# A change to a kernel

A Trainium2 kernel in raw Bass. Each change is traced through the code before it is run; then its result is given, and at the end why.

## The inputs

From the reference program:

~~~python
D_MODEL = 1024
BATCH = 1
SEQ = 1024
DEPTH = 1
DEC_BATCH = 8
DEC_SEQ = 4
PAST_LEN = 2048
PAGE_SIZE = 128
MLA_HEADS = 8
QK_NOPE_DIM = 64
QK_ROPE_DIM = 32
QK_HEAD_DIM = QK_NOPE_DIM + QK_ROPE_DIM
V_HEAD_DIM = 64
Q_LORA = 384
KV_LORA = 256
MLA_WIDTH = MLA_HEADS * V_HEAD_DIM
ROPE_THETA = 10000.0
SM_SCALE = QK_HEAD_DIM ** -0.5
Q_BLOCK = 128
POOL_WINDOWS = (2, 4, 8, 16)
POOL_GROUPS = len(POOL_WINDOWS)
POOL_WIDTH = D_MODEL // 2
POOL_GROUP_DIM = POOL_WIDTH // POOL_GROUPS
POOL_STATE = max(POOL_WINDOWS) - 1
MIX_WIDTH = MLA_WIDTH + POOL_WIDTH
IN_WIDTH = Q_LORA + KV_LORA + QK_ROPE_DIM + POOL_WIDTH
PEER_HEADS = 8
N_KEYS = 128
N_EXPERTS = N_KEYS * N_KEYS
PEER_TOPK = 16
PEER_KEY_DIM = 256
PEER_HALF = PEER_KEY_DIM // 2
PEER_BLOCK = 128
EPS = 1e-6
kernel_name = "hybrid_mla_pool_peer_step"
_drawn_inputs = setup_inputs
def setup_inputs(seed: int = 0) -> dict:
    key = jax.random.key(seed)
    ks = jax.random.split(key, 32)
    f32 = jnp.float32
    n_pages = PAST_LEN // PAGE_SIZE
    used = DEC_BATCH * n_pages
    n_phys = used + max(used // 4, 1)
    def nrm(k, shape, scale):
        return jax.random.normal(k, shape, f32) * scale
    def gain(k, n):
        return 1.0 + 0.05 * jax.random.normal(k, (n,), f32)
    page_table = jax.random.permutation(ks[5], n_phys)[:used].reshape(DEC_BATCH, n_pages).astype(jnp.int32)
    return {
        'x_prompt': nrm(ks[0], (BATCH, SEQ, D_MODEL), 1.0),
        'x_sample': nrm(ks[1], (DEC_BATCH, DEC_SEQ, D_MODEL), 1.0),
        'cache_kv_latent': nrm(ks[2], (n_phys, PAGE_SIZE, KV_LORA), 1.0),
        'cache_k_rope': nrm(ks[3], (n_phys, PAGE_SIZE, QK_ROPE_DIM), 1.0),
        'state_pool': nrm(ks[4], (DEC_BATCH, POOL_STATE, POOL_WIDTH), 1.0),
        'page_table': page_table,
        'g_attn': gain(ks[6], D_MODEL),
        'w_in': nrm(ks[7], (D_MODEL, IN_WIDTH), D_MODEL ** -0.5),
        'g_q_lat': gain(ks[8], Q_LORA),
        'w_q_up': nrm(ks[9], (Q_LORA, MLA_HEADS * QK_HEAD_DIM), Q_LORA ** -0.5),
        'g_kv_lat': gain(ks[10], KV_LORA),
        'g_q_nope': gain(ks[11], QK_NOPE_DIM),
        'g_q_rope': gain(ks[12], QK_ROPE_DIM // 2),
        'g_k_nope': gain(ks[13], QK_NOPE_DIM),
        'g_k_rope': gain(ks[14], QK_ROPE_DIM // 2),
        'w_uk': nrm(ks[15], (KV_LORA, MLA_HEADS, QK_NOPE_DIM), KV_LORA ** -0.5),
        'w_uv': nrm(ks[16], (KV_LORA, MLA_HEADS, V_HEAD_DIM), KV_LORA ** -0.5),
        'w_pool': nrm(ks[17], (POOL_GROUPS, POOL_GROUP_DIM, POOL_GROUP_DIM), POOL_GROUP_DIM ** -0.5),
        'pool_scale': gain(ks[18], POOL_WIDTH),
        'w_o': nrm(ks[19], (MIX_WIDTH, D_MODEL), MIX_WIDTH ** -0.5),
        'g_ffn': gain(ks[20], D_MODEL),
        'w_pq': nrm(ks[21], (D_MODEL, PEER_HEADS * PEER_KEY_DIM), D_MODEL ** -0.5),
        'peer_keys': nrm(ks[22], (PEER_HEADS, 2, N_KEYS, PEER_HALF), PEER_HALF ** -0.5),
        'peer_u': nrm(ks[23], (N_EXPERTS, D_MODEL), D_MODEL ** -0.5),
        'peer_v': nrm(ks[24], (N_EXPERTS, D_MODEL), 0.5),
    }
def setup_inputs(seed=0):
    import zlib
    import numpy as np
    out = dict(_drawn_inputs(seed))
    spreads = {}
    factors = {'g_q_lat': 4.287,
     'g_q_nope': 3.82,
     'g_q_rope': 6.869,
     'g_k_nope': 4.545,
     'g_k_rope': 5.041}
    for name, (base, spread) in spreads.items():
        noise = np.random.default_rng([zlib.crc32(name.encode()), seed]).standard_normal(out[name].shape)
        drawn = base * np.exp(spread * noise) if base else spread * noise
        out[name] = __import__('jax').numpy.asarray(drawn.astype(out[name].dtype))
    for name, factor in factors.items():
        out[name] = (out[name] * factor).astype(out[name].dtype)
    return out
~~~

## The kernel

This version passes the check below. Parts that the changes do not touch are left out, as marked.

~~~python
from contextlib import ExitStack
import numpy as np
import concourse.bass as bass
from concourse import mybir
F32 = mybir.dt.float32
F32R = mybir.dt.float32r
U32 = mybir.dt.uint32
I32 = mybir.dt.int32
ALU = mybir.AluOpType
ACT = mybir.ActivationFunctionType
AX = mybir.AxisListType.X
P = 128
D = 1024
KD = D // P
SEQ = 1024
DEC_B, DEC_S = 8, 4
NS = DEC_B * DEC_S
NT = SEQ + NS
TILES = SEQ // P + 1
PT_TILES = SEQ // P
NPAD = TILES * P
PAST = 2048
PAGES = PAST // P
H = 8
NOPE, ROPE, VD = 64, 32, 64
HD = NOPE + ROPE
HALF = ROPE // 2
QL, KVL = 384, 256
QT, CT = QL // P, KVL // P
PW = 512
G4 = 4
WINDOWS = (2, 4, 8, 16)
PSTATE = 15
IN_W = QL + KVL + ROPE + PW
EPS = 1e-6
SM = HD ** -0.5
NK = 128
# ... lines 38 to 44 stand in the diff
NB = 2
TD = DT // NB
GT = 68
GB = DT // GT
PICKS = H * TOPK
RING_G = 5
NEG = -3.0e38
def with_sems(nc, ctx, names, tag=""):
    sems = {n: nc.alloc_semaphore(tag + n) for n in names.split()}
    def release():
        nc.clear_and_free_semaphores(list(sems.values()))
        nc.all_engine_barrier()
    ctx.callback(release)
    return sems
def after(eng, sem, value):
    if isinstance(value, int) and value <= 0:
        return
    eng.wait_ge(sem, value)
class Gather:
    def __init__(self, nc, ctx, a):
        def sb(name, shape, dt=F32):
            return ctx.enter_context(nc.sbuf_tensor(name, shape, dt))
        self.tables = {"u": a["u_rows"], "v": a["v"].rearrange("i j d -> (i j) d")}
        self.got = [sb(f"x_got{k}", [P, D]) for k in range(RING_G)]
        self.y = [sb(f"x_y{g}", [P, D]) for g in range(TA)]
        self.hidden = sb("x_hidden", [P, TG, PICKS])
        self.gate = sb("x_gate", [P, TG, PICKS])
        self.expert = sb("x_expert", [P, TG, PICKS], U32)
        names = " ".join(f"x_got{k}" for k in range(RING_G))
        self.s = with_sems(nc, ctx, names + " x_used x_gelu x_zero x_w")
        self.order = []
        self.fetched = self.stepped = 0
        self.last = {}
        self.ready = 0
        self.planned = 0
    def plan(self, count):
        self.planned = min(self.planned + count, len(self.order))
        return self.planned + RING_G
    def fetch(self, pool, through):
        s = self.s
        for n in range(self.fetched, min(through, len(self.order))):
            phase, g, k = self.order[n]
            after(pool, s["x_used"], n - RING_G + 1)
            pool.indirect_dma_start(
                out=self.got[n % RING_G][:], out_offset=None, in_=self.tables[phase],
                in_offset=bass.IndirectOffsetOnAxis(ap=self.expert[:, g, k:k + 1], axis=0),
            ).then_inc(s[f"x_got{n % RING_G}"], 16)
            self.fetched = n + 1
    def step(self, dve, count=1):
        s = self.s
        for n in range(self.stepped, min(self.stepped + count, len(self.order))):
            phase, g, k = self.order[n]
            row = self.got[n % RING_G]
            dve.wait_ge(s[f"x_got{n % RING_G}"], 16 * (n // RING_G) + 16)
            if phase == "u":
                dve.scalar_tensor_tensor(out=row[:], in0=row[:], scalar=1.0, in1=self.y[g][:], op0=ALU.mult,
                                         op1=ALU.mult, accum_out=self.hidden[:, g, k:k + 1]).then_inc(s["x_used"], 1)
            else:
                if k:
                    dve.wait_ge(s["x_used"], self.last[g] + 1)
                else:
                    self.weights(dve, g)
                dve.scalar_tensor_tensor(out=self.y[g][:], in0=row[:], scalar=self.hidden[:, g, k:k + 1],
                                         in1=self.y[g][:], op0=ALU.mult, op1=ALU.add).then_inc(s["x_used"], 1)
            self.last[g] = n
            self.stepped = n + 1
    def gelu(self, act, g):
        last = max(n for n, (phase, tile, k) in enumerate(self.order) if phase == "u" and tile == g)
        act.wait_ge(self.s["x_used"], last + 1)
        act.activation(self.hidden[:, g, :], self.hidden[:, g, :], ACT.Gelu).then_inc(self.s["x_gelu"], 1)
    def weights(self, dve, g):
        s = self.s
        dve.wait_ge(s["x_gelu"], g + 1)
        dve.wait_ge(s["x_used"], self.last[g] + 1)
        dve.memset(self.y[g][:], 0.0).then_inc(s["x_zero"], 1)
        dve.tensor_tensor(self.hidden[:, g, :], self.hidden[:, g, :], self.gate[:, g, :], ALU.mult).then_inc(s["x_w"], 1)
        self.ready += 1
        dve.wait_ge(s["x_w"], self.ready)
        dve.wait_ge(s["x_zero"], self.ready)
def mixer_front(nc, a, t0, t1, qk_out, vall, kept, gather, steps):
    with ExitStack() as ctx:
# ... lines 126 to 132 left out
        w_uk, w_uv, ident = kept["w_uk"], kept["w_uv"], kept["ident"]
# ... lines 134 to 175 left out
        def _(sp):
# ... lines 177 to 198 left out
            if t0 == 0:
                sp.dma_start(kept["table"][:], a["page_table"].rearrange("b p -> (b p)").unsqueeze(0)
                             ).then_inc(s["f_kept"], 16)
                sp.dma_start(kept["g_k"][:], a["g_k_col"]).then_inc(s["f_kept"], 16)
                sp.dma_start(kept["newmask"][:], a["newmask"]).then_inc(s["f_kept"], 16)
# ... lines 204 to 218 left out
        def _(pe):
# ... lines 220 to 233 left out
            def rest(t, ahead):
# ... lines 235 to 257 left out
                for half, n in ((0, "f_tr0"), (1, "f_tr1")):
                    for i in range(H):
                        b = (5, 6, 7, 3)[2 * half + i // 4]
                        mm = pe.transpose(banks[b][0:HD, (i % 4) * P:(i % 4 + 1) * P], qk[:, half * H + i, :],
# ... lines 262 to 328 left out
        def _(dve):
# ... lines 330 to 339 left out
            def project(t):
# ... lines 341 to 344 left out
                gather.step(dve, steps[0])
# ... lines 346 to 348 left out
            def rest(t, ahead):
                rc = rope_c[:, t:t + 1, :]
                rs = rope_s[:, t:t + 1, :]
                gather.step(dve, steps[1])
# ... lines 353 to 372 left out
                gather.step(dve, steps[2])
                dve.wait_ge(s["f_kv"], t + 1)
                if t0 + t < PT_TILES:
                    dve.tensor_copy(vall[:, t0 + t:t0 + t + 1, :], banks[4][:, :].unsqueeze(1)).then_inc(s["f_vev"], 1)
# ... lines 377 to 401 left out
def prompt_attention(nc, a, t0, t1, qT, kT, vall, gather, steps):
    with ExitStack() as ctx:
# ... lines 404 to 432 left out
        def heads(eng, start, finish, row_end, finish_first=False):
            def step(head, following):
# ... lines 435 to 439 left out
            for n, head in enumerate(every):
                step(head, every[n + 1] if n + 1 < len(every) else None)
# ... lines 442 to 455 left out
        def _(pe):
            pe.wait_ge(s["a_in"], 32)
            def start(i, h, e):
                n, L = number(i, h), (i + 1) * P
                after(pe, s["a_exp"], n - 1)
                for c in range(0, L, 512):
                    w = min(512, L - c)
                    mm = pe.matmul(score[e][:, c:c + w], qT[0:HD, h, (i - t0) * P:(i - t0 + 1) * P], kT[0:HD, h, c:c + w],
                                   start=True, stop=True)
                mm.then_inc(s["a_s"], 1)
            def finish(i, h, e):
# ... lines 467 to 479 left out
                for k in range(i + 1):
                    if k % 4 == 0:
                        pe.wait_ge(s["a_pt"], batch_number(i, h, k // 4) + 1)
                    mm = pe.matmul(out[e], probT[e][:, k, :], vall[:, k, h * VD:(h + 1) * VD], start=k == 0,
# ... lines 484 to 515 left out
        def _(dve):
# ... lines 517 to 527 left out
            def finish(i, h, e):
                n = number(i, h)
                gather.step(dve, steps.get(i, 0))
# ... lines 531 to 538 left out
def sample_attention(nc, a, qk_s, kept, gather, steps, gelus):
    SQ = DEC_S * H
    with ExitStack() as ctx:
        def sb(name, shape, dt=F32):
            return ctx.enter_context(nc.sbuf_tensor(name, shape, dt))
        ident, w_uk, w_uv, g_k, newmask, table = (
            kept[n] for n in ("ident", "w_uk", "w_uv", "g_k", "newmask", "table"))
# ... lines 546 to 550 left out
        page = [sb(f"d_page{e}", [P, PAGES, KVL + ROPE]) for e in range(2)]
        latent_rows = [sb(f"d_latent{e}", [P, PAGES, KVL]) for e in range(2)]
        krT = [sb(f"d_krT{e}", [ROPE, PAGES, P]) for e in range(2)]
# ... lines 554 to 556 left out
        krsq = sb("d_krsq", [P, PAGES, ROPE])
        krss = sb("d_krss", [P, PAGES])
        kss2 = [sb(f"d_kss{e}", [P, PAGES, H]) for e in range(2)]
        s_all2 = [sb(f"d_s{e}", [P, PAGES + 1, SQ]) for e in range(2)]
# ... lines 561 to 566 left out
        pT = sb("d_pT", [P, PAGES + 1, SQ])
# ... lines 568 to 588 left out
        def sequences(eng, begin, pages, tail, unrolled=False):
# ... lines 590 to 592 left out
            def pair(m):
# ... lines 594 to 596 left out
            if unrolled:
                for m in range(DEC_B // 2 - 1):
                    pair(m)
            else:
                with eng.Fori(0, DEC_B // 2 - 1) as m:
                    pair(m)
            one(DEC_B - 1, 1, DEC_B // 2, tail(DEC_B - 2, 0, DEC_B // 2))
            for step in tail(DEC_B - 1, 1, DEC_B // 2).values():
                step()
        @block.sync
        def _(sp):
            def each_page(b):
                for p in range(PAGES):
                    yield p, sp.value_load(table[0:1, bass.ds(b * PAGES + p, 1)], min_val=0, max_val=n_phys - 1)
# ... lines 611 to 640 left out
        def _(pe):
# ... lines 642 to 649 left out
            def pages(b, e, n, tail):
                cols = bass.ds(b * DEC_S, DEC_S)
                for p in range(PAGES):
                    if p == 0:
                        pe.wait_ge(first_in[e], 32 * FIRST * n)
                    elif p == FIRST:
                        pe.wait_ge(rest_in[e], 32 * (PAGES - FIRST) * n)
                    after(pe, s["d_sq"], b * PAGES + p - 1)
                    after(pe, s["d_sev"], b * PAGES + p - 1)
# ... lines 659 to 667 left out
                    if p == 0:
                        pe.wait_ge(s["d_knew"], b + 1)
                        after(pe, s["d_smask"], b)
                        for h in range(H):
                            mm = pe.matmul(new[0:DEC_S, h * DEC_S:(h + 1) * DEC_S], k_new[:, h, :],
                                           qk_s[0:HD, h, bass.ds(b * DEC_S, DEC_S)], start=True, stop=True)
# ... lines 674 to 676 left out
            def tail(t, e, n):
# ... lines 678 to 689 left out
                def turn_rest():
# ... lines 691 to 693 left out
                    pe.transpose(new[0:SQ, 2 * SQ:2 * SQ + DEC_S], s_all[0:DEC_S, PAGES, :],
                                 ident[0:DEC_S, 0:DEC_S]).then_inc(s["d_tr"], 1)
                def probs():
                    pe.wait_ge(s["d_exp"], t + 1)
                    for p in range(PAGES):
# ... lines 699 to 703 left out
                def latent():
                    pe.wait_ge(latent_in[e], 16 * (PAGES + 1) * n)
                    pe.wait_ge(s["d_pt"], 2 * t + 2)
                    for p in range(PAGES):
                        pe.matmul(lat[0:SQ, 0:KVL], pT[:, p, :], latent_rows[e][:, p, :], start=p == 0, stop=False)
                    pe.matmul(lat[0:SQ, 0:KVL], pT[0:DEC_S, PAGES, :], c_now[e][:], start=False,
# ... lines 710 to 729 left out
        def _(act):
# ... lines 731 to 737 left out
            def pages(b, e, n, tail):
                for p in range(PAGES):
                    if p == ROTARY:
                        act.wait_ge(first_in[e], 32 * FIRST * n)
                        act.wait_ge(rest_in[e], 32 * (PAGES - FIRST) * n)
# ... lines 743 to 747 left out
                    act.wait_ge(s["d_mm"], b * PAGES + p + 1)
                    after(act, s["d_red"], b * PAGES + p - 1)
# ... lines 750 to 753 left out
            def tail(t, e, n):
# ... lines 755 to 774 left out
                def probs():
                    act.wait_ge(s["d_lat"], t)
                    act.wait_ge(s["d_ptr"], 2 * t + 1)
                    act.activation(pT[:, 0:PAGES, :], misc[0][:, :].rearrange("p (k t) -> p k t", t=SQ),
                                   ACT.Copy).then_inc(s["d_pt"], 1)
                    act.wait_ge(s["d_ptr"], 2 * t + 2)
                    act.activation(pT[0:DEC_S, PAGES, :], misc[1][0:DEC_S, 0:SQ], ACT.Copy).then_inc(s["d_pt"], 1)
# ... lines 782 to 795 left out
        def _(dve):
            dve.memset(eps[:], EPS).then_inc(s["d_eps"], 1)
            dve.tensor_scalar(qg[:], qk_s[0:NOPE, 0:H, 0:NS], g_k[0:NOPE, :], None, ALU.mult).then_inc(s["d_qg"], 1)
            dve.tensor_scalar(qr[:], qk_s[NOPE:HD, 0:H, 0:NS], g_k[NOPE:HD, :], None,
                              ALU.mult).then_inc(s["d_qg"], 1)
            def begin(b):
                after(dve, s["d_new"], b)
                dve.tensor_copy(k_new[:], qk_s[0:HD, H:2 * H, bass.ds(b * DEC_S, DEC_S)]).then_inc(s["d_knew"], 1)
                after(dve, s["d_tr"], 5 * (b - 1))
            def pages(b, e, n, tail):
                kss, s_all = kss2[e], s_all2[e]
                for p in range(PAGES):
# ... lines 808 to 813 left out
                    dve.wait_ge(s["d_mm"], b * PAGES + p + 1)
                    dve.tensor_copy(s_all[:, p, :], st[p % 2][:, 0:SQ]).then_inc(s["d_sev"], 1)
                    gather.step(dve, steps[p])
                    dve.wait_ge(s["d_sq"], b * PAGES + p + 1)
                    dve.tensor_reduce(kss[:, p, :], sq[p % 2][:].rearrange("p (h n) -> p h n", n=NOPE), AX,
                                      ALU.add).then_inc(s["d_red"], 1)
                dve.wait_ge(s["d_red"], (b + 1) * PAGES)
                dve.wait_ge(s["d_krss"], b + 1)
                dve.tensor_tensor(kss[:], kss[:], krss[:].unsqueeze(2).to_broadcast((P, PAGES, H)),
                                  ALU.add).then_inc(s["d_ks1"], 1)
                dve.wait_ge(s["d_new"], b + 1)
                dve.tensor_tensor(s_all[0:DEC_S, PAGES, :].rearrange("p (h t) -> p h t", t=DEC_S),
# ... lines 826 to 830 left out
                dve.wait_ge(s["d_sev"], (b + 1) * PAGES)
                sv = s_all[:, 0:PAGES, :].rearrange("p k (h t) -> p (k h) t", t=DEC_S)
                dve.tensor_tensor(sv, sv, kss[:].rearrange("p k h -> p (k h)").unsqueeze(2)
                                  .to_broadcast((P, PAGES * H, DEC_S)), ALU.mult).then_inc(s["d_s1"], 1)
# ... lines 835 to 852 left out
def mixer_out(nc, a, t0, t1, part, gather, steps, gelus):
    with ExitStack() as ctx:
# ... lines 855 to 883 left out
        def tiles(eng, pool, rest):
            def kind(t):
                return (0, None) if t == 0 else (3, 4) if t == PT_TILES else (1, 2)
# ... lines 887 to 891 left out
        def valid(t):
            return NS if t0 + t == PT_TILES else P
        def load_rows(eng, t):
            at = t0 + t
            eng.dma_start(rows_now[:], a["pin_d"][at * P:at * P + P, :]).then_inc(s["o_rows_in"], 16)
            older = a["pin_d"][at * P - P:at * P, :] if 0 < at < PT_TILES else a["state"]
# ... lines 898 to 1004 left out
        def _(dve):
# ... lines 1006 to 1012 left out
            def rest(t, ahead):
                gather.step(dve, steps[0])
# ... lines 1015 to 1024 left out
                gather.step(dve, steps[1])
# ... lines 1026 to 1034 left out
def router(nc, a, t0, t1, queries_of, picks, gather, g0, g1):
    with ExitStack() as ctx:
        tag = f"t{t0}"
        T = t1 - t0
        WIDE = T * P
# ... lines 1040 to 1050 left out
        qT = [sb(f"r_qT{e}", [P, WIDE]) for e in range(2)]
# ... lines 1052 to 1102 left out
        def _(pe):
# ... lines 1104 to 1116 left out
            def score(j, e):
                pe.wait_ge(s["r_qev"], QB * j + QB)
                after(pe, s["r_sev"], BANKS * j)
                for t in range(T):
                    mm = pe.matmul(s_b[t // 4][:, (t % 4) * NK:(t % 4 + 1) * NK], qT[e][:, t * P:(t + 1) * P],
# ... lines 1122 to 1143 left out
        def _(act):
# ... lines 1145 to 1148 left out
            def query(j, e, b):
# ... lines 1150 to 1152 left out
                act.activation(qT[e][:, at:at + n], q_b[(QB * e + b) % 2][:, 0:n],
                               ACT.Copy).then_inc(s["r_qev"], 1)
            def score(m, e, half):
                act.wait_ge(s["r_s"], 2 * m + half + 1)
                after(act, s["c_fi2"], m - 1)
                for c in range(BANKS):
                    n = min(4, T - 4 * c)
                    act.activation(scores[e][:, 4 * c:4 * c + n, half, :],
# ... lines 1161 to 1187 left out
        def _(pool):
# ... lines 1189 to 1199 left out
            def tail(m, e):
                def pick():
                    for k in range(2):
# ... lines 1203 to 1206 left out
                        for step, n in enumerate((8, 4, 2, 1)):
                            pool.wait_ge(s["c_pk"], PICK * (2 * m + k) + step + 1)
# ... lines 1209 to 1214 left out
        def _(dve):
            dve.memset(pad[:], 0.0).then_inc(s["c_pad"], 1)
            if FULL < WIDE:
                for e in range(2):
                    dve.memset(qT[e][:, FULL:WIDE], 0.0).then_inc(s["r_zero"], 1)
# ... lines 1220 to 1368 left out
def experts(nc, a, h2_dense, y, gather, late):
# ... lines 1370 to 1374 left out
    with ExitStack() as ctx:
# ... lines 1376 to 1523 left out
        def _(dve):
# ... lines 1525 to 1534 left out
            def weigh(j, slot, free, row_step):
                g, half = j // 4 % 2, j % 4
                dve.wait_ge(g_in[g], 16 * (j // 8) + 16)
                after(dve, s["e_y"], free)
                for b in range(NB):
                    dve.wait_ge(s["e_gelu"], NB * j + b + 1)
                    w3 = lambda x: x.rearrange("p (b t) -> p b t", t=GT)
                    dve.tensor_tensor(w3(wf[b][:]), w3(wf[b][:]), gate[g][:, GBB * b:GBB * (b + 1), half, :],
                                      ALU.mult).then_inc(s["e_wf"], 1)
                    row_step(b)
                    dve.wait_ge(s["e_wh"], NB * j + b + 1)
                    cols = slice(b * TD, (b + 1) * TD)
                    dve.tensor_tensor(wl[slot][:, cols], wf[b][:], wh[slot][:, cols].bitcast(F32),
                                      ALU.subtract).then_inc(s["e_wl"], 1)
            def add(m, first, row_step):
                n = 0
                for k in range(KD):
                    for b in range(NB):
                        dve.wait_ge(s["e_y"], YB * m + n + 1)
                        after(dve, s["e_yadd"], YB * m)
                        cols = slice(b * TD, (b + 1) * TD)
                        if first:
                            dve.tensor_copy(y[:, k, cols], y_b[n % YBANKS][:, 0:TD]).then_inc(s["e_yadd"], 1)
                        else:
                            dve.tensor_tensor(y[:, k, cols], y_b[n % YBANKS][:, 0:TD], y[:, k, cols],
                                              ALU.add).then_inc(s["e_yadd"], 1)
                        row_step(n)
                        n += 1
            def row_steps(slot):
                gather.step(dve, steps_through(slot + 1) - steps_through(slot))
            def body(i, last):
                for c in range(1, 9):
                    if not last or c < 7:
                        split_u(8 * i + c + 1, (c + 1) % 2)
                    h, q = divmod(c - 1, 4)
                    if q in (0, 2):
                        split_v(2 * i + h, q // 2)
                    at = SLOTS * (2 * i + h) + NB * q
                    if not last or c < 8:
                        weigh(8 * i + c, SLOT[c], YB * (2 * i + (c + 3) // 4 - 1), lambda b: row_steps(at + b))
                    else:
                        for b in range(NB):
                            row_steps(at + b)
                    if q == 3:
                        add(2 * i + h, i == 0 and h == 0, lambda n: row_steps(SLOTS * (2 * i + h) + 4 * NB + n))
            split_u(0, 0)
            split_u(1, 1)
            weigh(0, 0, 0, lambda b: None)
            for i in range(BODIES):
                body(i, i == BODIES - 1)
def finish(nc, a, y, gather):
    with ExitStack() as ctx:
        ident = ctx.enter_context(nc.sbuf_tensor("z_ident", [P, P], F32))
        x1 = ctx.enter_context(nc.sbuf_tensor("z_x1", [P, TILES, D], F32))
        bank = [ctx.enter_context(nc.psum_tensor(f"z_b{e}", [P, D], F32)) for e in range(2)]
        s = with_sems(nc, ctx, "z_id z_in0 z_in1 z_in2 z_tr z_add z_st")
        x_in = [s["z_in0"], s["z_in1"], s["z_in2"]]
        rows = [P] * PT_TILES + [NS]
        block = ctx.enter_context(nc.Block())
        @block.sync
        def _(sp):
            sp.dma_start(ident[:], a["ident"]).then_inc(s["z_id"], 16)
            for t, n in enumerate(rows):
                sp.dma_start(x1[0:n, t, :], a["x1_d"][t * P:t * P + n, :]).then_inc(x_in[t // 3], 16)
            for t, n in enumerate(rows):
                sp.wait_ge(s["z_add"], 2 * t + 2)
                sp.dma_start(a["y_all"][t * P:t * P + n, :], x1[0:n, t, :]).then_inc(s["z_st"], 16)
            sp.wait_ge(s["z_st"], 16 * TILES)
        @block.tensor
        def _(pe):
            pe.wait_ge(s["z_id"], 16)
            for t in range(TG, TILES):
                n = rows[t]
                if t >= TG + 2:
                    pe.wait_ge(s["z_add"], 2 * (t - 1))
                for k in range(KD):
                    mm = pe.transpose(bank[t % 2][0:n, k * P:(k + 1) * P],
                                      y[:, k, t * P - GTOK:t * P - GTOK + n], ident[:])
                mm.then_inc(s["z_tr"], 1)
        @block.vector
        def _(dve):
            for t, n in enumerate(rows):
                if t >= TG:
                    dve.wait_ge(s["z_tr"], t - TG + 1)
                dve.wait_ge(x_in[t // 3], 16 * 3)
                for c in range(2):
                    cols = slice(c * 512, (c + 1) * 512)
                    more = gather.y[t][0:n, cols] if t < TG else bank[t % 2][0:n, cols]
                    dve.tensor_tensor(x1[0:n, t, cols], more, x1[0:n, t, cols], ALU.add).then_inc(s["z_add"], 1)
# ... lines 1624 to 1632 stand in the diff
    n = min(len(rest), len(u))
    return both + rest[n:] + u[n:] + [("v", g, k) for k in range(PICKS) for g in range(TA, TG)]
def build_step(nc, a):
    a["pin_d"] = nc.dram_tensor("pin_d", [NPAD, PW], F32).ap()
    a["mixT_d"] = nc.dram_tensor("mixT_d", [P, G4, NPAD], F32).ap()
    a["x1_d"] = nc.dram_tensor("x1_d", [NPAD, D], F32).ap()
    a["h2_d"] = nc.dram_tensor("h2_d", [NPAD, D], F32).ap()
    a["gates_d"] = nc.dram_tensor("gates_d", [P, GB, NK, GT], F32).ap()
    with ExitStack() as whole:
        def sb(ctx, name, shape, dt=F32):
            return ctx.enter_context(nc.sbuf_tensor(name, shape, dt))
        gather = Gather(nc, whole, a)
        gather.order = early_order()
        with ExitStack() as attention:
            kept = {"ident": sb(attention, "ident_kept", [P, P]), "w_uk": sb(attention, "w_uk_kept", [P, CT, H * NOPE]),
                    "w_uv": sb(attention, "w_uv_kept", [P, CT, H * VD]),
                    "g_k": sb(attention, "g_k_kept", [HD, 1]),
                    "newmask": sb(attention, "newmask_kept", [DEC_S, H, DEC_S]),
                    "table": sb(attention, "table_kept", [1, DEC_B * PAGES], I32)}
            qk_s = sb(attention, "qk_s", [P, 2 * H, P])
            with ExitStack() as prompt:
                kT = sb(prompt, "kT", [P, H, SEQ])
                vall = sb(prompt, "vall", [P, PT_TILES, H * VD])
                def columns(qT, first):
                    def out(which, t):
                        if t == PT_TILES:
                            return qk_s[:, which * H:(which + 1) * H, :]
                        if which:
                            return kT[:, :, t * P:(t + 1) * P]
                        return qT[:, :, (t - first) * P:(t - first + 1) * P]
                    return out
                with nc.sbuf_tensor("qT_early", [P, H, TA * P], F32) as qT:
                    mixer_front(nc, a, 0, TA, columns(qT, 0), vall, kept, gather, (0, 0, 0))
                    prompt_attention(nc, a, 0, TA, qT, kT, vall, gather, {})
                with nc.sbuf_tensor("h2h_early", [P, KD, TA * P], F32R) as h2h, \
                        nc.sbuf_tensor("h2l_early", [P, KD, TA * P], F32R) as h2l:
                    mixer_out(nc, a, 0, TA, lambda k, t: (h2h, h2l)[k][:, :, t * P:(t + 1) * P], gather, (0, 0), ())
# ... lines 1670 to 1677 stand in the diff
            with nc.sbuf_tensor("h2h_rows", [P, KD, GTOK - TA * P], F32R) as h2h, \
                    nc.sbuf_tensor("h2l_rows", [P, KD, GTOK - TA * P], F32R) as h2l:
                def part(k, t):
                    if t < TG:
                        return (h2h, h2l)[k][:, :, (t - TA) * P:(t - TA + 1) * P]
                    return dense[k][:, :, (t - TG) * P:min((t - TG + 1) * P, DT)]
                mixer_out(nc, a, TA, TILES, part, gather, (6, 8), (1,))
                with nc.sbuf_tensor("picks", [P, 3, NPAD - GTOK], F32) as picks:
                    late = GTOK - TA * P
                    blocks = [(0, late, (h2h, h2l), 0)] + [(late + b * TD, TD, dense, b * TD) for b in range(NB)]
                    router(nc, a, TA, TILES, blocks, picks, gather, TA, TG)
                    gate_matrix(nc, a, picks)
# ... lines 1690 to 1696 stand in the diff
    pos = np.zeros(NPAD, f)
    pos[:SEQ] = np.arange(SEQ)
    pos[SEQ:NT] = PAST + np.tile(np.arange(DEC_S), DEC_B)
    inv = (np.float32(10000.0) ** (-np.arange(HALF, dtype=f) / f(HALF))).astype(f)
    ang = (pos[:, None] * inv[None, :]).astype(f)
    cos, sin = np.cos(ang), np.sin(ang)
    tiles = lambda m: np.ascontiguousarray(m.reshape(TILES, P, ROPE).transpose(1, 0, 2).astype(f))
    out = {
        "ident": np.eye(P, dtype=f),
        "rope_c": tiles(np.concatenate([cos, cos], 1)),
        "rope_s": tiles(np.concatenate([-sin, sin], 1)),
        "causal": np.where(np.arange(P)[None, :] <= np.arange(P)[:, None], f(0), f(NEG)),
        "iota": np.tile(np.arange(P, dtype=f), (P, 1)),
    }
    band = np.zeros((P, 5, G4, P), f)
    t = np.arange(P)
    for g, w in enumerate(WINDOWS):
        for kind, at, count in ((0, 0, np.minimum(w, t + 1)), (1, 0, np.full(P, w)), (2, -P, np.full(P, w))):
            src = t[:, None] + at
            inside = (src <= t[None, :]) & (src > t[None, :] - w)
            band[:, kind, g, :] = np.where(inside, f(1) / count[None, :].astype(f), f(0)) - (src == t[None, :])
        for b in range(DEC_B):
            for o in range(DEC_S):
                for r in range(DEC_S):
                    band[b * DEC_S + r, 3, g, b * DEC_S + o] = (r <= o and r > o - w) / f(w) - (r == o)
                for r in range(PSTATE):
                    band[b * PSTATE + r, 4, g, b * DEC_S + o] = (r - PSTATE > o - w) / f(w)
    out["band"] = band
    ok = np.arange(DEC_S)[:, None] <= np.arange(DEC_S)[None, :]
    out["newmask"] = np.ascontiguousarray(np.broadcast_to(np.where(ok, f(0), f(NEG))[:, None, :], (DEC_S, H, DEC_S)))
    return out
def layouts(i):
    f = np.float32
    c = np.ascontiguousarray
    x = np.zeros((NPAD, D), f)
    x[:SEQ], x[SEQ:NT] = i["x_prompt"][0], i["x_sample"].reshape(NS, D)
    rows = lambda w, k: c(w.reshape(k, P, -1).transpose(1, 0, 2))
    lat, kr = i["cache_kv_latent"], i["cache_k_rope"]
    n_phys = lat.shape[0]
    page = np.zeros((n_phys, P, KVL + ROPE), f)
    page[:, :, 0:KVL] = lat.transpose(0, 2, 1).reshape(n_phys, CT, P, P).transpose(0, 2, 1, 3).reshape(n_phys, P, KVL)
    page[:, :, KVL:] = kr
    state = np.zeros((P, PW), f)
    state[:DEC_B * PSTATE] = i["state_pool"].reshape(DEC_B * PSTATE, PW)
    u = i["peer_u"].reshape(NK, NK, KD, P)
    v = i["peer_v"].reshape(NK, NK, D)
    return {
        "x": x,
        "xT": c(x.T.reshape(KD, P, NPAD).transpose(1, 0, 2)),
        "w_in": rows(i["w_in"], KD), "w_q_up": rows(i["w_q_up"], QT),
        "w_uk": rows(i["w_uk"].reshape(KVL, -1), CT), "w_uv": rows(i["w_uv"].reshape(KVL, -1), CT),
        "w_ukT": c(i["w_uk"].transpose(2, 1, 0)),
        "g_attn": c(i["g_attn"].reshape(KD, P).T), "g_q_lat": c(i["g_q_lat"].reshape(QT, P).T),
        "g_kv_lat": i["g_kv_lat"][None], "g_q_nope": i["g_q_nope"][None], "g_q_rope": i["g_q_rope"][None],
        "g_k_nope": i["g_k_nope"][None], "g_k_rope": i["g_k_rope"][None],
        "g_k_col": c(np.concatenate([i["g_k_nope"], i["g_k_rope"], i["g_k_rope"]])[:, None]),
        "page": page, "page_rows": lat, "page_krT": c(kr.transpose(0, 2, 1)),
        "page_table": i["page_table"].astype(np.int32, copy=False),
        "state": state, "state_pool": i["state_pool"],
        "w_pool": c(i["w_pool"].transpose(1, 0, 2)), "pool_scale": c(i["pool_scale"].reshape(G4, P).T),
        "w_o": rows(i["w_o"], KD), "g_ffn": c(i["g_ffn"].reshape(KD, P).T), "g_ffn_row": i["g_ffn"][None],
        "w_pq": c(i["w_pq"].reshape(KD, P, HP, P).transpose(2, 1, 0, 3)),
        "keysT": c(i["peer_keys"].reshape(HP, NK, P).transpose(2, 0, 1)),
        "uT": c(u.transpose(1, 3, 2, 0)),
        "v": v, "u_rows": i["peer_u"],
    }
OUTS = {
    "y_all": [NT, D], "kv_all": [NPAD, KVL], "kr_all": [NPAD, ROPE],
    "pool_prompt": [PSTATE, PW], "pool_sample": [DEC_B, PSTATE, PW],
}
def kernel(**inputs):
    import concourse.bacc as bacc
    from concourse.bass_utils import run_bass_kernel_spmd
    arrays = {**layouts({k: np.asarray(v) for k, v in inputs.items()}), **shape_constants()}
    nc = bacc.Bacc("TRN2", target_bir_lowering=False, num_devices=1)
    a = {n: nc.dram_tensor(n, list(v.shape), mybir.dt.from_np(v.dtype), kind="ExternalInput").ap()
         for n, v in arrays.items()}
    for n, shape in OUTS.items():
        a[n] = nc.dram_tensor(n, shape, F32, kind="ExternalOutput").ap()
    build_step(nc, a)
# ... lines 1777 to 1781 left out
~~~

## The check

Each version is built for the chip and then run in the instruction-level simulator with its race detector on. The run must end, and the outputs must be finite and agree with the reference within bounds. A version can fail by a data race, a semaphore race, a deadlock, NaN or inf, wrong values, a read of memory that it has not written, or a refusal by the build. The simulator fills memory that was never written with NaN and refuses most reads of bytes that still belong to an earlier tile.

## Change 1, to the kernel above

~~~diff
--- before.py
+++ after.py
@@ -38,7 +38,7 @@
 HP = 16
 TOPK = 16
 TB = NT // 3
-TA = 3
+TA = 2
 TG = 4
 GTOK = TG * P
 DT = NT - GTOK
@@ -1624,9 +1624,7 @@
 def early_order():
     u = [[("u", g, k) for k in range(PICKS)] for g in range(TA)]
     v = [[("v", g, k) for k in range(PICKS)] for g in range(TA)]
-    half = PICKS // 2
-    return (u[0] + u[1] + [step for pair in zip(u[2], v[0]) for step in pair] + v[1][:half]
-            + [step for pair in zip(v[1][half:], v[2]) for step in pair] + v[2][half:])
+    return u[0] + [step for pair in zip(u[1], v[0]) for step in pair] + v[1]
 def late_order(rest):
     u = [("u", g, k) for k in range(PICKS) for g in range(TA, TG)]
     both = [step for pair in zip(rest, u) for step in pair]
@@ -1670,8 +1668,8 @@
                     router(nc, a, 0, TA, [(0, TA * P, (h2h, h2l), 0)], None, gather, 0, TA)
                 with nc.sbuf_tensor("qT_late", [P, H, (PT_TILES - TA) * P], F32) as qT:
                     mixer_front(nc, a, TA, TILES, columns(qT, TA), vall, kept, gather, (4, 2, 8))
-                    prompt_attention(nc, a, TA, PT_TILES, qT, kT, vall, gather, {3: 1, 4: 2, 5: 3, 6: 4, 7: 4})
-            sample_attention(nc, a, qk_s, kept, gather, [2] * PAGES, (0,))
+                    prompt_attention(nc, a, TA, PT_TILES, qT, kT, vall, gather, {2: 1, 3: 1, 4: 2, 5: 3, 6: 4, 7: 4})
+            sample_attention(nc, a, qk_s, kept, gather, [1, 1, 1, 2] * (PAGES // 4), (0,))
         with ExitStack() as peer:
             gather.y += [sb(peer, f"x_y{g}", [P, D]) for g in range(TA, TG)]
             dense = (sb(peer, "h2h", [P, KD, DT], F32R), sb(peer, "h2l", [P, KD, DT], F32R))
@@ -1690,7 +1688,7 @@
             begun = gather.planned + RING_G
             gather.order = gather.order[:begun] + late_order(gather.order[begun:])
             y = sb(peer, "y", [P, KD, DT])
-            experts(nc, a, dense, y, gather, (2, *range(TA, TG)))
+            experts(nc, a, dense, y, gather, range(TA, TG))
             finish(nc, a, y, gather)
 def shape_constants():
     f = np.float32
~~~

### Trace

1. The hunks, in order.
- `TA = 2`: the early pass covers tiles 0 and 1. `qT_early` and `h2h_early` shrink, `qT_late` grows to 6 tiles, `h2h_rows` to 256 columns, `x_y2` moves to the `peer` scope, and `late` becomes 256.
- `early_order`: 512 entries instead of 768; touches `x_used`, `x_got*`, `x_gelu`.
- `prompt_attention` steps gain `2: 1`; `sample_attention` steps become `[1, 1, 1, 2] * 4`, 20 per sequence instead of 32.
- `experts` gets gelus (2, 3) instead of (2, 3) built as `(2, *range(3, 4))`.

2. Layout of the order. Old: u0 at 0-127, u1 at 128-255, u2/v0 at 256-511, v1 from 512. New: u0 at 0-127, u1/v0 alternating at 128-383 (first v0 at 129, last u1 at 382), v1 at 384-511.

3. Steps per phase, new. The late `mixer_front` runs 7 tiles at 4+2+8 = 14: 98 steps, entries 0-97. `prompt_attention` steps once per head in `finish`: 8 × (1+1+2+3+4+4) = 120, entries 98-217. `sample_attention`: 8 × 20 = 160, up to 377. `mixer_out`: 7 × 14 = 98, up to 475. These counts assume each printed `gather.step` is traced once per tile, head or page; `step` advances Python state (`self.stepped`), and the vector call of `sequences`, which has an `unrolled` option, is left out.

4. Same count, old. Front 6 × 14 = 84; attention 8 × 14 = 112, total 196; sample 256, total 452; `mixer_out` 84, total 536. The first v0 (257) falls in `sample_attention`, which carries gelus `(0,)`. The first v1 (512) falls in `mixer_out`, which carries `(1,)`. The count agrees with both constants of the passing code, so the model of step 3 stands.

5. When is the first v entry met now? Entry 129 is `("v", 0, 0)`. Attention starts at entry 98: tile 2 takes 98-105, tile 3 takes 106-113, tile 4 takes two per head from 114, so head 7 of tile 4 takes 128 and 129. At 129, `k` is 0 and `step` calls `self.weights(dve, g)`, whose first line is `dve.wait_ge(s["x_gelu"], g + 1)`, a wait for value 1.

6. Who increments `x_gelu`? Only `gelu`: `act.activation(...ACT.Gelu).then_inc(self.s["x_gelu"], 1)`. `mixer_front` and `prompt_attention` have no `gelus` parameter; the first function given one is `sample_attention` with `(0,)`. Can the scalar engine reach it while the vector engine is stopped? Each phase makes its semaphores in the manner of `with_sems`, whose `release` ends in `nc.all_engine_barrier()`; the call inside `prompt_attention` is left out. Apart from the barrier, tiles 5-7 still need vector work in `finish`, which stands behind the stopped wait in the vector stream. The scalar engine's gelu for tile 0 comes in a later phase and the vector engine holds at entry 129 inside tile 4, which points to a cycle.

7. How much could the count be off? To keep entry 129 out of `prompt_attention`, front and attention together would need at most 129 steps. Attention alone gives 120, and one tile of the front adds 14, already 134. Whether tile 8 steps in the front only moves the stop from tile 4 to tile 5 (84+8+8+16 = 116, tile 5 covers 116-139). The wait lies inside `prompt_attention` under either reading.

8. Later gelus, briefly. The last u1 is entry 382, inside `mixer_out` (378-475), where gelu 1 waits for `x_used` ≥ 383 and v1 at 384 waits for `x_gelu` ≥ 2; consistent, subject to where the scalar stream places it, which is left out. `begun` is 476+5 = 481; `late_order` interleaves 31 remaining v1 entries with u of tiles 2 and 3, and `gather.y += ... range(TA, TG)` supplies `y[2]`. None of this is reached before step 5's wait.

9. Space. `qT_late` is 8 × 768 × 4 = 24 KiB, up 4 KiB, while `x_y2` (4 KiB) leaves that scope: level. In `peer`, `x_y2` is back, and `h2h_rows` plus `h2l_rows` go from 8 KiB to 16 KiB. The router's `T` goes from 6 to 7: `qT` grows by 512 bytes each, and scores still fit two banks of four tiles. `blocks` widths are 256 and `TD` = 272, both under 512. The router's allocations are left out, so the total cannot be formed; a refusal for space stays possible.

10. Weighing. The wait on `x_gelu` at entry 129 is met on every schedule, before the phase that holds its first increment, and nothing earlier in the run changes in kind. A build refusal for space would come first but is not shown by printed lines. The forecast is a deadlock in the late `prompt_attention`, with the vector engine stopped in `weights` for tile 0.

Verdict before the run: it deadlocks (chance of passing: 6 in 100).

### Result

The version deadlocked.

~~~text
DeadlockException: Deadlock detected!
simulate(): machine quiescent with 21 timeline(s) still parked — deadlock:
  Core 0: DVE waits for ACT, ACT waits for PE, PE waits for DVE.
  The program has branches, so an instruction said to be still to come may never run.
  Core 0: DVE is stuck at I-6105 (EventSemaphore, just before kernel.py:119): x_gelu (Sem106) is 0 and must be >= 1. ACT I-10673 (Activation, kernel.py:114) would add 1, but comes 133 instructions after I-5535, where ACT is stuck; 3 more instructions would add to it.
  Core 0: ACT is stuck at I-5535 (EventSemaphore, just before kernel.py:512): t2a_ot (Sem120) is 2 and must be >= 3. PE I-4791 (Matmult, kernel.py:489) would add 1, but comes 3 instructions after I-4788, where PE is stuck; 3 more instructions would add to it.
  Core 0: PE is stuck at I-4788 (Matmult, kernel.py:489): t2a_o (Sem119) is 23 and must be >= 24. DVE I-6116 (TensorScal
~~~

## Trying a fix

Steps 5 and 6 name it: DVE wants `x_gelu` (0) at 1, ACT wants `t2a_ot` (2) at 3, and PE wants `t2a_o` (23) at 24, head 7 of tile 4. The cut message fits. The new `early_order` must keep v0 out until `sample_attention`.

~~~diff
--- before.py
+++ after.py
@@ -1625,5 +1625,5 @@
     u = [[("u", g, k) for k in range(PICKS)] for g in range(TA)]
     v = [[("v", g, k) for k in range(PICKS)] for g in range(TA)]
-    return u[0] + [step for pair in zip(u[1], v[0]) for step in pair] + v[1]
+    return u[0] + u[1] + v[0] + v[1]
 def late_order(rest):
     u = [("u", g, k) for k in range(PICKS) for g in range(TA, TG)]
~~~

The first v0 moves from 129 to 256, inside `sample_attention` (218-377), and v1 stays at 384, six steps into `mixer_out`, which carries gelu 1. The stop at head 23 confirms the count of 98 in the front, and the build passed on space. The risks are where ACT places gelu 1, and `late_order`, where v of tile 2 directly follows the last u at 768. Passing is likelier than not. Chance of passing: 73 in 100.

The patched version passed the check.

The run confirms that the order of entries was the fault and that ACT's gelu 1 comes in time for entry 384; the patched version was not run on a chip. The patch cures the fault and gives up the alternation of u1 with v0. In `late_order` the last u is entry 767, and 768 is the first v of tile 2.

## Why change 1 failed

The first `("v", g, 0)` entry of a tile calls `weights`, which waits for `x_gelu` to reach `g + 1`, so that tile's gelu has to be reachable while DVE stands there. Before the change the order protected this: the first v0 was entry 257, after 196 steps in front and attention.

A chip would hang too (not run): the Trainium skill's "Debugging Trainium Hangs" names unsatisfiable semaphore waits as a cause.

The trace in hindsight. Step 5 decided it, by placing the first v0 entry in tile 4, head 7; step 6 found the first increment in a later phase. Step 3 rested on left-out loop lines, checked in step 4 against the old gelu arguments, and the place of the stop agrees with its count. Step 6 calls `sample_attention` the first function given a `gelus` argument; the early `mixer_out` has one before it, but it is the empty tuple and adds no gelu. Step 6 also rested partly on a left-out barrier; the message closes the cycle without it, through the waits of ACT and PE. The space doubt of step 9 is settled, since the version built and ran. Step 8's doubt on gelu 1 was not run for the order of the change; in the patched version the last u1 is entry 255, v1 still starts at 384, and the run ends.

To carry over. When a work list consumed a fixed number of steps per phase is reordered or its step counts change, add up the steps per phase and find the phase in which each entry carrying a cross-engine wait falls. The engine that increments that semaphore must be able to reach the increment while the waiting engine stands still. Where an all-engine barrier ends each phase, the increment must therefore stand in that phase or an earlier one.
